# A change to a kernel

A Trainium2 kernel in raw Bass. Each change is traced through the code before it is run; then its result is given, and at the end why.

## The inputs

From the reference program:

~~~python
D_MODEL = 1024
BATCH = 1
SEQ = 256
DEPTH = 2
HEAD_DIM = 64
MLA_HEADS = D_MODEL // 2 // HEAD_DIM
MLA_NOPE = 64
MLA_ROPE = 32
MLA_QK = MLA_NOPE + MLA_ROPE
MLA_V = HEAD_DIM
Q_LORA = 3 * D_MODEL // 8
KV_LORA = D_MODEL // 4
ROPE_THETA = 10000.0
Q_BLOCK = 128
DIL_HEADS = D_MODEL // 2 // HEAD_DIM
DIL_HD = HEAD_DIM
DIL_PATTERNS = ((128, 1), (512, 4), (2048, 16))
DIL_Q_BLOCK = 64
N_BUCKETS = 32
MAX_DIST = 1024
MIX_WIDTH = MLA_HEADS * MLA_V + DIL_HEADS * DIL_HD
IN_SPLITS = (Q_LORA, KV_LORA, MLA_ROPE, DIL_HEADS * DIL_HD, DIL_HEADS * DIL_HD, DIL_HEADS * DIL_HD)
IN_WIDTH = sum(IN_SPLITS)
D_FF = 2816
CONV_W = 3
EPS = 1e-6
GRID_W = 64
CTX_LEN = 256
ATTN_W = D_MODEL // 2
N_Q_HEADS = ATTN_W // HEAD_DIM
N_KV_HEADS = max(1, N_Q_HEADS // 4)
GQA_GROUP = N_Q_HEADS // N_KV_HEADS
KV_W = N_KV_HEADS * HEAD_DIM
ROPE_AXIS_DIM = HEAD_DIM // 2
FOURIER_W = D_MODEL // 4
FOURIER_GROUPS = 4
FOURIER_GROUP_DIM = FOURIER_W // FOURIER_GROUPS
HYENA_BANDS = 16
def setup_inputs(seed=0):
    out = dict(first_inputs(seed))
    for name, value in second_inputs(seed + 1).items():
        if name != "x":
            out[name + "_2"] = value
    return out
def setup_inputs(seed=0):
    import zlib
    import numpy as np
    out = dict(_drawn_inputs(seed))
    spreads = {}
    factors = {'attn_norm': 7.655,
     'g_cq': 8.0,
     'g_ckv': 8.0,
     'g_mla_q': 8.0,
     'g_mla_k': 8.0,
     'g_dil_q': 8.0,
     'g_dil_k': 8.0,
     'conv_b': 5.238,
     'g_pre_mix_2': 3.54,
     'g_post_mix_2': 16.594,
     'g_post_ffn_2': 20.339,
     'g_q_2': 8.0,
     'g_k_2': 8.0,
     'b_hy_conv_2': 30.431,
     'hy_b1_2': 6.263,
     'hy_fr1_2': 8.0,
     'hy_b2_2': 4.174,
     'hy_fr2_2': 8.0,
     'b_ffn_conv_2': 7.129,
     'g_pre_ffn_2': 3.62}
    for name, (base, spread) in spreads.items():
        noise = np.random.default_rng([zlib.crc32(name.encode()), seed]).standard_normal(out[name].shape)
        drawn = base * np.exp(spread * noise) if base else spread * noise
        out[name] = jnp.asarray(drawn.astype(out[name].dtype))
    for name, factor in factors.items():
        out[name] = (out[name] * factor).astype(out[name].dtype)
    return out
~~~

## The kernel

This version passes the check below. Parts that the changes do not touch are left out, as marked.

~~~python
from contextlib import ExitStack
import numpy as np
import concourse.bass as bass
from concourse import mybir
F32 = mybir.dt.float32
I32 = mybir.dt.int32
FR = mybir.dt.float32r
ALU = mybir.AluOpType
ACT = mybir.ActivationFunctionType
AX_X = mybir.AxisListType.X
P = 128
SEQ, D, L = 256, 1024, 2
KD = D // P
NT = SEQ // P
HEADS, HD, MQK, ROPE = 8, 64, 96, 32
QL, KVL = 384, 256
# ... lines 17 to 33 left out
COLS = [("attn_norm", 16), ("ffn_norm", 16), ("g_cq", 6), ("g_ckv", 4), ("g_dil_q", 2), ("g_dil_k", 2),
# ... lines 35 to 38 left out
HALF = ("g_dil_q", "g_dil_k", "hy_b1_2", "hy_fr1_2", "hy_b2_2", "hy_fr2_2")
COL = {}
_at = 0
for _n, _r in COLS:
    COL[_n] = _at
    _at += _r
NCOLS = _at
NGRP = (NCOLS + P - 1) // P
def constants():
# ... lines 48 to 77 left out
    hot = np.zeros((33, 512))
    hot[buck, np.arange(512)] = 1.0
    cnt = (n <= 64) * 1 + ((n % 4 == 0) & (n <= 256)) * 1 + ((n % 16 == 0) & (n <= 1024)) * 1
    hot[32] = np.where(cnt > 0, np.log(np.maximum(cnt, 1)), -1e30)
# ... lines 82 to 89 left out
def build(nc, A, out, known):
    ctx = ExitStack()
    def sb(name, shape, dt=F32):
# ... lines 93 to 95 left out
    with ctx:
# ... lines 97 to 102 left out
        colp = sb("colp", [P, NGRP * P])
# ... lines 104 to 107 left out
        ss = sb("ss", [P, 64])
        rr = sb("rr", [P, 64])
# ... lines 110 to 115 left out
        posi = sb("posi", [P, 2], mybir.dt.int32)
        posf = sb("posf", [P, 2])
        csil = sb("csil", [P, 2, 8])
# ... lines 119 to 125 left out
        def w_at(off, *shape):
            n = int(np.prod(shape))
            v = W[:, off:off + n]
            names = "abcde"[:len(shape)]
            return v.rearrange("p (%s) -> p %s" % (" ".join(names), " ".join(names)),
                               **{c: s for c, s in zip(names[:-1], shape[:-1])}) if len(shape) > 1 else v
# ... lines 132 to 139 left out
        stage = w_at(8192, NGRP, P)
        toep = w_at(0, HEADS, TOEP)
        rcs = w_at(3072, 2, NT, 16)
# ... lines 143 to 176 left out
        V_full = sem("V_full")
        V_free = sem("V_free")
# ... lines 179 to 182 left out
        cond_silu = sem("cond_silu")
# ... lines 184 to 196 left out
        latent_norm = sem("latent_norm")
        mla_heads = sem("mla_heads")
        modulation_ready = sem("modulation_ready")
        ones_written = sem("ones_written")
# ... lines 201 to 203 left out
        rope_in = sem("rope_in")
        row_max = sem("row_max")
        rows_in = sem("rows_in")
        rows_normalised = sem("rows_normalised")
        silu_done = sem("silu_done")
        sine_arg = sem("sine_arg")
        sine_done = sem("sine_done")
        sum_of_squares = sem("sum_of_squares")
        table_in = sem("table_in")
        table_out = sem("table_out")
        table_spread = sem("table_spread")
        vector_step = sem("vector_step")
        x_in = sem("x_in")
# ... lines 217 to 236 left out
        def mark(cat, *key, by=1):
            count[cat] = count.get(cat, 0) + by
            marks[(cat,) + key] = count[cat]
            if cat in ("V_free", "S_free"):
                marks[(cat,) + key] = marks[("n", cat[0]) + key] + 1
            return by
        def at(cat, *key):
            return known.get((cat,) + key, 1)
        def bank(kind, *key):
            n = known.get(("n", kind) + key, 0)
            return (PSV if kind == "V" else PSS)[:, n % 4, :]
# ... lines 248 to 251 left out
        lat = view(S2, 3200, NT, QL + KVL)
# ... lines 253 to 260 left out
        def col(name, k, rows=P):
# ... lines 262 to 295 left out
        def add_ffn(wu, wd, ph):
            first_piece[ph, "up"] = len(pieces)
            for j in range(NJ):
                add_tiles(kt_cols(wu, j * P, P), kt_cols(wu, DFF + j * P, P))
            first_piece[ph, "down"] = len(pieces)
            for j in range(0, NJ, 2):
                r = wd[j * P:(j + 2) * P, :].rearrange("(k p) n -> p k n", p=P)
                halves = [(slice(k, k + 1), slice(0, D)) for k in range(2)]
                add_split(2, D, [(halves[k], r[:, k:k + 1, :]) for k in range(2)], halves)
        MOD1 = [{"start": [], "latent": [0], "heads": [1, 2], "ffn": [3, 4]},
                {"start": [5, 6], "latent": [7], "heads": [8, 9], "ffn": [10, 11]}]
        MOD2 = [{"start": [0, 1], "heads": [2], "ffn": [3, 4, 5, 6, 7], "end": [8, 9, 10, 11]},
                {"start": [], "heads": [], "ffn": [], "end": []}]
        def add_mod(l, cs):
            for c in cs:
                for h in range(2):
                    add_raw(A["w_mod_2"][l, h * D // 2:(h + 1) * D // 2, :], 512 * c, 512)
        for l in range(L):
            ph = ("b1", l)
            wi = A["w_in"][l]
            add_mod(0, MOD1[l]["start"])
# ... lines 317 to 320 left out
            add_mod(0, MOD1[l]["latent"])
            for c in range(2):
                add_raw(A["w_uq"][l], 384 * c, 384)
# ... lines 324 to 329 left out
        for l in range(L):
# ... lines 331 to 341 left out
            add_mod(1, MOD2[l]["ffn"])
            add_ffn(A["w_up_2"][l], A["w_down_2"][l], ph)
            add_mod(1, MOD2[l]["end"])
        def slot_view(i):
            kin, n, _ = chunks[i]
            return ring[:, i % SLOTS, 0:kin * n].rearrange("p (k n) -> p k n", k=kin)
        def piece_views(p):
            i, (ks, cs), _ = pieces[p]
            k, n = ks.stop - ks.start, cs.stop - cs.start
            hi, lo = (t[:, p % PIECES, 0:k * n].rearrange("p (k n) -> p k n", k=k) for t in (wH, wL))
            return slot_view(i)[:, ks, cs], hi, lo
        def same_section(p, q):
            while pieces[q][2] != pieces[p][2]:
                q -= 1
            return q
        relb = ones33[0:33, 0:HEADS]
        hot = w_at(12032, 512)[0:33, :]
        tabrow = w_at(17792, 512)[0:HEADS, :]
        invf = w_at(12544, 16)
        sarg = view(S2, 0, 2, NT, 16)
        sar2 = view(S2, 64, 2, NT, 16)
        sar3 = view(S2, 128, 2, NT, 16)
        bands = {0: view(xs[:, 2:4, :].rearrange("p a b -> p (a b)"), 0, 5, TOEP), 5: w_at(16512, 3, TOEP)}
        flip = w_at(17664, P)
        H0 = 5376
# ... lines 367 to 431 left out
        def _(pe):
# ... lines 433 to 436 left out
            def open_(kind, *key):
                n = nth[kind]
                nth[kind] += 1
                marks[("n", kind) + key] = n
                if n >= 4:
                    pe.wait_ge(FREE[kind], n - 3)
                return (PSV if kind == "V" else PSS)[:, n % 4, :]
            def mm(o, a, b, start=True, stop=True):
                return pe.matmul(o, a, b, start=start, stop=stop, skip_group_check=True)
# ... lines 446 to 568 left out
            def hyena_filter(l, part):
                ph = ("filter", l)
                hw1, hw2, hw3 = hws[l]
                if part == 0:
                    pe.wait_ge(block2_in, at("block2_in", "all"))
                    mm(open_("V", ph, "h1")[0:64, 0:SEQ], hw1, zt).then_inc(V_full, mark("V_full", ph, "h1"))
                if part == 1:
                    pe.wait_ge(sine_done, at("sine_done", ph, 1))
                    mm(open_("V", ph, "h2")[0:64, 0:SEQ], hw2, h1[0:64, :]).then_inc(V_full, mark("V_full", ph, "h2"))
                if part == 2:
                    pe.wait_ge(sine_done, at("sine_done", ph, 2))
                    for t in range(NT):
                        mm(open_("V", ph, "h3", t), h2[0:64, t * P:(t + 1) * P], hw3).then_inc(V_full, mark("V_full", ph, "h3", t))
# ... lines 582 to 592 left out
            def ffn(ph, ntok, tiles, act):
                for j in range(NJ):
                    if ph == ("b1", L - 1) and j in FILTER_AT:
# ... lines 596 to 598 left out
                banks = [(t, h, "VS"[t % 2], open_("VS"[t % 2], ph, "down", t, h)) for t in tiles for h in range(2)]
# ... lines 600 to 604 left out
                    if j == NJ - 1:
                        ins.then_inc(FULL[kind], mark(kind + "_full", ph, "down", t, h))
            pe.wait_ge(ident_in, at("ident_in", "all"))
# ... lines 608 to 621 stand in the diff
                modulation(0, MOD1[l]["latent"])
                for kin, base, off in ((3, 0, 0), (2, 3, QL)):
                    for t in range(NT):
                        pe.wait_ge(latent_norm, at("latent_norm", ph, base, t))
                        transposes("VS"[t], (ph, "lat", base, t),
                                   [(lat[:, t, off + k * P:off + (k + 1) * P], slice(k * P, k * P + P)) for k in range(kin)])
                for base, kin, n in ((0, 3, 384), (3, 2, 512)):
                    pe.wait_ge(V_free, at("V_free", ph, "lat", base, 0))
                    pe.wait_ge(S_free, at("S_free", ph, "lat", base, 1))
                    for c in range(2):
                        if base == 0 or c == 0:
                            w = chunk()
                        project(latT[:, base:base + kin, :], w, n, range(NT), (ph, "lift", base, c), c0=n * c if base else 0)
# ... lines 635 to 649 left out
                if l == 0:
                    pe.wait_ge(table_spread, at("table_spread", "all"))
                    for h in range(HEADS):
                        src = bands[0][:, h, :] if h < 5 else bands[5][:, h - 5, :]
                        mm(open_("V", "band", h)[:, 0:TOEP], flip, src).then_inc(V_full, mark("V_full", "band", h))
# ... lines 655 to 662 left out
                have_features(ph + ("ffn",), range(NT))
                ffn(ph, SEQ, range(NT), act1)
            for l in range(L):
# ... lines 666 to 669 left out
                def gate_rows(which):
                    for v in range(nt // 2):
                        pe.wait_ge(gate_diag, at("gate_diag", ph, which, v))
                        for h in range(2):
                            b = open_("V", ph, "gate", which, v, h)
# ... lines 675 to 683 stand in the diff
                for m in range(6):
                    tile_split(ntok, ph, "hy", m)
                wf = chunk()
                for s in range(nt // 2):
                    for t in range(NT):
                        pe.wait_ge(FREE["VS"[t]], at("VS"[t] + "_free", ph, "kvf", 2 * s + t))
                    for f in range(2):
                        b = open_("S", ph, "fl", s, f)
                        accum(b[:, :], [(ft[:, 2 * s + t, f * P:(f + 1) * P], foul[:, t, :]) for t in range(NT)], "S", (ph, "fl", s, f))
                    pe.wait_ge(S_free, at("S_free", ph, "fl", s, 1))
                    b = open_("S", ph, "fd", s)
# ... lines 695 to 734 left out
                modulation(1, MOD2[l]["ffn"])
                to_features(ph + ("ffn",), range(nt))
                gate_rows(1)
# ... lines 738 to 748 stand in the diff
                    if who == "pe":
                        sp.wait_ge(used, n)
                    else:
                        sp.wait_ge(piece_split, n)
                v = slot_view(i)
                for (ks, cs), src in parts:
                    sp.dma_start(v[:, ks, cs], src).then_inc(loaded[i % SLOTS], 16)
        def ffn_products(gp, ph, ntok, act):
            def product(j):
                gp.wait_ge(silu_done, at("silu_done", ph, j))
                if j == 0 and ph[0] == "b1":
# ... lines 760 to 781 left out
        def _(gp):
            def load(o, i, cat, *key):
                gp.dma_start(o, i).then_inc(SEM[cat], mark(cat, *key, by=16))
            gp.memset(ones[:, :], 1.0).then_inc(ones_written, mark("ones_written", "all"))
            gp.memset(ones33[:, :], 1.0).then_inc(ones_written, mark("ones_written", "all"))
            gp.memset(stage[:, NGRP - 1, :], 0.0).then_inc(ones_written, mark("ones_written", "all"))
            gp.wait_ge(ones_written, at("ones_written", "all"))
# ... lines 789 to 795 left out
            for l in range(L):
                if l:
                    gp.wait_ge(mla_heads, at("mla_heads", ("b1", l - 1)))
                for j, nm in enumerate(("g_mla_q", "g_mla_k")):
                    load(gq1[:, j, :], A[nm][l:l + 1, :].to_broadcast([P, MQK]), "gain1_in", l)
                if l == 0:
                    gp.wait_ge(V_free, at("V_free", "table"))
                    load(tab_dram, tabrow, "table_out", "all")
                    gp.wait_ge(table_out, at("table_out", "all"))
# ... lines 805 to 807 left out
                if l == L - 1:
                    gp.wait_ge(V_free, at("V_free", ("b1", l), "out", 1, 1))
# ... lines 810 to 815 left out
                    for t in range(NT):
                        load(xs[:, 2 + t, :], A["ctx_2"][0, t * P:(t + 1) * P, :], "block2_in", "all")
                    for f in range(L):
                        for j, nm in enumerate(("g_q_2", "g_k_2")):
                            load(gq2[:, f, j, :], A[nm][f:f + 1, :].to_broadcast([P, HD]), "block2_in", "all")
                ffn_products(gp, ("b1", l), SEQ, act1)
            for l in range(L):
                ffn_products(gp, ("b2", l), SEQ if l == L - 1 else 512, act2)
            gp.wait_ge(residual_updated, at("residual_updated", ("b2", L - 1), "ffn", 1))
            for t in range(NT):
                load(out[0, t * P:(t + 1) * P, :], xs[:, t, :], "out_stored", "all")
            gp.wait_ge(out_stored, at("out_stored", "all"))
        @block.vector
        def _(v):
            steps = [0]
            newest = [V_free, 1]
            def step():
                steps[0] += 1
                mark("vector_step", steps[0])
                return 1
            def told(cat, *key):
                by = mark(cat, *key)
                newest[0], newest[1] = SEM[cat], marks[(cat,) + key]
                return by
            def wrap(x, k, r):
                v.tensor_scalar(k, x, INV2PI, MAGIC, ALU.mult, ALU.add).then_inc(vector_step, step())
                v.wait_ge(vector_step, steps[0])
                v.tensor_scalar(k, k, MAGIC, None, ALU.subtract).then_inc(vector_step, step())
                v.wait_ge(vector_step, steps[0])
                src = x
                for c in (C1, C2, C3):
                    v.scalar_tensor_tensor(r, k, -c, src, ALU.mult, ALU.add).then_inc(vector_step, step())
                    v.wait_ge(vector_step, steps[0])
                    src = r
                return v.tensor_scalar(r, r, PI_IN, -PI_IN, ALU.min, ALU.max)
            def rms(dst, sums, n, scale=None):
                v.wait_ge(newest[0], newest[1])
                v.wait_ge(vector_step, steps[0])
                x, y, t = nwt[0:P, 0, 0:size(dst)], dst, nwt[0:P, 1, 0:size(dst)]
                if len(dst.shape) == 3:
                    x, t = (a.rearrange("p (t h) -> p t h", h=dst.shape[2]) for a in (x, t))
                v.tensor_scalar(x, sums, n * EPS, None, ALU.add).then_inc(vector_step, step())
                v.wait_ge(vector_step, steps[0])
                v.tensor_scalar(t.bitcast(I32), x.bitcast(I32), 1, None, ALU.logical_shift_right).then_inc(vector_step, step())
                v.wait_ge(vector_step, steps[0])
                v.tensor_scalar(y.bitcast(I32), t.bitcast(I32), -1.0, 1597463007.0, ALU.mult, ALU.add).then_inc(vector_step, step())
                v.wait_ge(vector_step, steps[0])
                for _ in range(3):
                    v.tensor_tensor(t, y, y, ALU.mult).then_inc(vector_step, step())
                    v.wait_ge(vector_step, steps[0])
                    v.scalar_tensor_tensor(t, t, -0.5, x, ALU.mult, ALU.mult).then_inc(vector_step, step())
                    v.wait_ge(vector_step, steps[0])
                    v.scalar_tensor_tensor(y, t, 1.5, y, ALU.add, ALU.mult).then_inc(vector_step, step())
                    v.wait_ge(vector_step, steps[0])
                if scale is not None:
                    v.tensor_scalar(dst, dst, scale, None, ALU.mult).then_inc(vector_step, step())
                    v.wait_ge(vector_step, steps[0])
# ... lines 873 to 881 left out
            def split_out(dst, src, cat, *key):
                k, c = dst
                v.tensor_copy(hH[:, k, c], src).then_inc(vector_step, step())
                v.wait_ge(vector_step, steps[0])
                return v.tensor_tensor(hL[:, k, c], src, hH[:, k, c].bitcast(F32), ALU.subtract).then_inc(SEM[cat], told(cat, *key))
            def to_features(ph, tiles, gain, shift=None, mod=(0, ()), before=None):
                tiles = list(tiles)
                for i in range(len(tiles) + 2):
                    if i < len(tiles):
                        t = tiles[i]
                        if before:
                            before(t)
# ... lines 894 to 899 stand in the diff
                        t = tiles[i - 1]
                        if i >= 3:
                            v.wait_ge(feat_split, at("feat_split", ph, tiles[i - 3]))
                        v.wait_ge(V_full, at("V_full", ph, "hT", t))
                        b = bank("V", ph, "hT", t)
                        for k in range(4):
                            o, src = raw_h[:, t % 2, k, :], b[:, k * P:(k + 1) * P]
                            if shift:
                                ins = v.tensor_scalar(o, src, gain(k, t), shift(k, t), ALU.mult, ALU.add)
                            else:
                                ins = v.tensor_scalar(o, src, gain(k, t), None, ALU.mult)
# ... lines 911 to 916 left out
            def add_down(ph):
                def add(t):
                    if t >= NT:
                        return
                    for h in range(2):
# ... lines 922 to 924 left out
                        v.tensor_tensor(x, x, b[:, :], ALU.add).then_inc(FREE["VS"[t]], told("VS"[t] + "_free", ph, "down", t, h))
                return add
            def attention(ph, units):
                n = len(units)
                for i in range(n + 4):
                    if i < n:
                        u = units[i]
                        g = u["nseg"]
                        if u["bias"] is not None:
# ... lines 934 to 939 left out
                            src = sc(i)
                        else:
                            v.wait_ge(S_full, at("S_full", ph, "score", i))
                            src = bank("S", ph, "score", i)
# ... lines 944 to 978 left out
                        v.tensor_copy(mrow[:, :], bank("V", "modrow", l, cs[i])[0:2, :]).then_inc(V_free, told("V_free", "modrow", l, cs[i]))
# ... lines 980 to 982 left out
                    v.tensor_tensor(modc[:, l, :, 4 * c:4 * c + 4], bank("V", "modcol", l, c)[:, 0:8].rearrange("p (m v) -> p v m", v=2),
                                    colp[:, m:m + 4].unsqueeze(1).to_broadcast([P, 2, 4]), ALU.add).then_inc(V_free, told("V_free", "modcol", l, c))
            def hyena_filter(l, part):
                ph = ("filter", l)
                if part < 2:
# ... lines 988 to 990 left out
                    v.tensor_scalar(ha[0:64, :], bank("V", ph, h)[0:64, 0:SEQ], col(bn, l, 64), col(fn, l, 64),
                                    ALU.add, ALU.mult).then_inc(V_free, told("V_free", ph, h))
                    v.wait_ge(V_free, at("V_free", ph, h))
                    wrap(ha[0:64, :], hk[0:64, :], ha[0:64, :]).then_inc(sine_arg, told("sine_arg", ph, part + 1))
                if part == 2:
                    v.wait_ge(block2_in, at("block2_in", "all"))
                    for t in range(NT):
                        v.wait_ge(V_full, at("V_full", ph, "h3", t))
                        v.tensor_tensor(hfil[:, t, :], bank("V", ph, "h3", t), decay[:, t, :], ALU.mult).then_inc(V_free, told("V_free", ph, "h3", t))
                    v.wait_ge(V_free, at("V_free", ph, "h3", 1))
                    v.tensor_tensor(hsum[:, :, :], hfil[:, :, 0:HYW], hfil[:, :, HYW:512], ALU.add).then_inc(vector_step, step())
                    v.tensor_tensor(hdif[:, :, :], hfil[:, :, 0:HYW], hfil[:, :, HYW:512], ALU.subtract).then_inc(vector_step, step())
# ... lines 1003 to 1013 left out
                        v.tensor_copy(KFL[l][:, f_, :, :], bank("V", ph, "KF", f_).rearrange("p (r c) -> p r c", r=2)).then_inc(V_free, told("V_free", ph, "KF", f_))
            def ffn_taps(ph, ntok, wname, l):
                for j in range(NJ):
# ... lines 1017 to 1019 left out
                    for g in range(2):
# ... lines 1021 to 1025 left out
                        taps(b[g], cbuf(2 * j + g)[:, 0:ntok], ntok, col(wname, l * 132 + u), None, True).then_inc(vector_step, step())
# ... lines 1027 to 1030 left out
                        taps(b[g], cbuf(2 * j + g)[:, 0:ntok], ntok, None, col(wname, l * 132 + 88 + u), False).then_inc(V_free, told("V_free", ph, "up", j, g))
            def rotate(x1, x2, c, s, tmp):
                v.tensor_tensor(tmp[0], x1, c, ALU.mult)
                v.tensor_tensor(tmp[1], x2, s, ALU.mult)
                v.tensor_tensor(tmp[2], x2, c, ALU.mult)
                v.tensor_tensor(tmp[3], x1, s, ALU.mult).then_inc(vector_step, step())
# ... lines 1037 to 1067 stand in the diff
                v.tensor_copy(lat[:, 0, 0:QL], b[:, 0:QL]).then_inc(V_free, told("V_free", ph, "in", 0, 0))
                splits_to(first_piece[ph, "in", 1] + 3)
                v.wait_ge(V_full, at("V_full", ph, "in", 1, 0))
                b = bank("V", ph, "in", 1, 0)
                v.tensor_copy(lat[:, 0, QL:QL + KVL], b[:, 0:KVL])
                v.tensor_copy(qk[:, 0, 8:16, 64:96], b[:, KVL:KVL + ROPE].unsqueeze(1).to_broadcast([P, 8, ROPE])).then_inc(V_free, told("V_free", ph, "in", 1, 0))
                for c in range(3):
                    splits_to(first_piece[ph, "in", 2 + c] + 3)
                    v.wait_ge(V_full, at("V_full", ph, "in", 2 + c, 0))
                    b = bank("V", ph, "in", 2 + c, 0)
# ... lines 1078 to 1089 stand in the diff
                    b = bank("V", ph, "lat", base, 0)
                    for k in range(kin):
                        ins = v.tensor_scalar(latT[:, base + k, 0:P], b[:, k * P:(k + 1) * P], col(nm, l * kin + k), None, ALU.mult)
                    ins.then_inc(V_free, told("V_free", ph, "lat", base, 0))
# ... lines 1094 to 1096 left out
                    v.tensor_copy(qk[:, 0, 4 * c:4 * c + 4, :], b[:, 0:384].rearrange("p (h d) -> p h d", h=4)).then_inc(V_free, told("V_free", ph, "lift", 0, c, 0))
# ... lines 1098 to 1101 left out
                    v.tensor_copy(vh[:, 0, 4 * c:4 * c + 4, :], bh[:, :, 64:128]).then_inc(V_free, told("V_free", ph, "lift", 3, c, 0))
                v.wait_ge(head_squares, at("head_squares", ph, "dil"))
                v.tensor_reduce(hr[:, 0:32].rearrange("p (k h) -> p k h", k=8), sqd.rearrange("p k (h d) -> p k h d", h=4),
                                    AX_X, ALU.add).then_inc(vector_step, step())
# ... lines 1106 to 1108 left out
                v.tensor_scalar(hk_, hk_, float(np.sqrt(HD)), None, ALU.mult).then_inc(vector_step, step())
# ... lines 1110 to 1114 left out
                v.wait_ge(newest[0], newest[1])
                v.wait_ge(vector_step, steps[0])
                v.tensor_reduce(hr[:, 0:32], sq_heads.rearrange("p (h d) -> p h d", h=32), AX_X, ALU.add).then_inc(vector_step, step())
                v.wait_ge(vector_step, steps[0])
                rms(hr[:, 0:32], hr[:, 0:32], MQK)
                v.tensor_scalar(hk_, hk_, float(np.sqrt(MQK)), None, ALU.mult).then_inc(vector_step, step())
                v.wait_ge(vector_step, steps[0])
                v.tensor_tensor(x, x, hr[:, 0:32].unsqueeze(2).to_broadcast([P, 32, MQK]), ALU.mult).then_inc(vector_step, step())
                v.wait_ge(vector_step, steps[0])
                v.wait_ge(gain1_in, at("gain1_in", l))
                for j in range(2):
                    x = qk[:, :, 8 * j:8 * j + 8, :]
                    v.tensor_tensor(x, x, gq1[:, j, :].unsqueeze(1).unsqueeze(1).to_broadcast([P, NT, 8, MQK]), ALU.mult).then_inc(vector_step, step())
                v.wait_ge(vector_step, steps[0])
                v.wait_ge(sine_done, at("sine_done", "rope"))
# ... lines 1130 to 1148 left out
                        v.tensor_copy(toep[:, h, :], bank("V", "band", h)[:, 0:TOEP]).then_inc(V_free, told("V_free", "band", h))
                attention(ph, units1)
                for c in range(2):
                    splits_to(first_piece[ph, "out", c] + 3, 0 if c else 2)
                    for t in range(NT if c == 0 else 0):
# ... lines 1154 to 1156 left out
                        v.tensor_tensor(x, x, b[:, :], ALU.add).then_inc(V_free, told("V_free", ph, "out", c, t))
                def add_out(t):
                    v.wait_ge(V_full, at("V_full", ph, "out", 1, t))
                    x = xs[:, t, 512:D]
                    v.tensor_tensor(x, x, bank("V", ph, "out", 1, t), ALU.add).then_inc(V_free, told("V_free", ph, "out", 1, t))
# ... lines 1162 to 1165 left out
            for l in range(L):
# ... lines 1167 to 1170 left out
                if l == 0:
                    v.wait_ge(block2_in, at("block2_in", "all"))
# ... lines 1173 to 1175 left out
                for w, (pre, post) in enumerate((("g_pre_mix_2", "g_post_mix_2"), ("g_pre_ffn_2", "g_post_ffn_2"))):
                    gcols = [colp[:, COL[n] + 8 * l:COL[n] + 8 * l + 8].unsqueeze(1).to_broadcast([P, 2, 8]) for n in (pre, post)]
                    v.scalar_tensor_tensor(modg[:, w, :, :], modc[:, l, :, 24 * w + 8:24 * w + 16], 1.0, gcols[0], ALU.add, ALU.mult).then_inc(vector_step, step())
                    v.tensor_tensor(gac[:, w, :, :], modc[:, l, :, 24 * w + 16:24 * w + 24], gcols[1], ALU.mult).then_inc(vector_step, step())
                v.wait_ge(vector_step, steps[0])
                v.tensor_copy(posf[:, 0:1], modg[:, 0, 0, 0:1]).then_inc(modulation_ready, told("modulation_ready", ph))
                v.wait_ge(vector_step, steps[0])
                def gate_rows(w):
                    for s in range(nt // 2):
                        if s:
                            v.wait_ge(V_full, at("V_full", ph, "gate", w, s - 1, 1))
                        for k in range(KD):
                            ins = v.tensor_scalar(diag[:, k, :], ident[:, :], gac[:, w, s, k:k + 1], None, ALU.mult)
                        ins.then_inc(gate_diag, told("gate_diag", ph, w, s))
                        for h in range(2):
                            v.wait_ge(V_full, at("V_full", ph, "gate", w, s, h))
                            b = bank("V", ph, "gate", w, s, h)
                            v.tensor_copy(gg[:, s, h * 512:(h + 1) * 512], b[:, :]).then_inc(V_free, told("V_free", ph, "gate", w, s, h))
                def post(stage_, tiles):
                    for t in tiles:
                        v.wait_ge(sum_of_squares, at("sum_of_squares", ph, "post", stage_, t))
                        rms(rr[:, 4 + t:5 + t], ss[:, 4 + t:5 + t], D, SQD)
# ... lines 1198 to 1206 stand in the diff
                    b = bank("V", ph, "q", t)
                    v.tensor_copy(bqk[:, t, 0:8, :].rearrange("p (j g) d -> p g j d", g=2),
                                       b[:, :].rearrange("p (g j d) -> p g j d", g=2, d=HD)).then_inc(V_free, told("V_free", ph, "q", t))
# ... lines 1210 to 1218 left out
                for m in range(6):
# ... lines 1220 to 1224 left out
                    taps(b, c, ntok, col("w_hy_conv_2", 18 * l + m), None, True).then_inc(vector_step, step())
# ... lines 1226 to 1233 left out
                for t0, t1, h0, h1_ in parts:
                    n, nh = t1 - t0, h1_ - h0
                    h_ = hr[:, 0:40].rearrange("p (t h) -> p t h", t=4)[:, t0:t1, h0:h1_]
                    v.tensor_reduce(h_, sqb[:, t0:t1, h0:h1_, :], AX_X, ALU.add).then_inc(vector_step, step())
# ... lines 1238 to 1240 left out
                    v.tensor_scalar(hk_, hk_, float(np.sqrt(HD)), None, ALU.mult).then_inc(vector_step, step())
                    v.wait_ge(vector_step, steps[0])
                    x = bqk[:, t0:t1, h0:h1_, :]
                    v.tensor_tensor(x, x, h_.unsqueeze(3).to_broadcast([P, n, nh, HD]), ALU.mult).then_inc(vector_step, step())
# ... lines 1245 to 1268 left out
                    v.tensor_copy(uT.rearrange("p t c -> p (t c)"), b[:, :]).then_inc(V_free, told("V_free", ph, "uT", s))
# ... lines 1270 to 1298 left out
                    v.tensor_copy(bqT[:, 0:4, t * P:(t + 1) * P], b[:, :].rearrange("p (k n) -> p k n", k=4)).then_inc(V_free, told("V_free", ph, "bqT", t))
# ... lines 1300 to 1306 left out
                            v.tensor_copy(mixo[:, t, c * 512:(c + 1) * 512], b[:, :]).then_inc(V_free, told("V_free", ph, "out", c, t))
# ... lines 1308 to 1319 left out
                        v.tensor_copy(mixo[:, t, h * 512:(h + 1) * 512], b[:, :]).then_inc(V_free, told("V_free", ph, "down", t, h))
# ... lines 1321 to 1324 left out
        def _(ac):
# ... lines 1326 to 1363 left out
            def attention(ph, units):
                n = len(units)
                for i in range(n + 2):
                    if i < n:
# ... lines 1368 to 1371 left out
                        src = sc(i)
                        if u["bias"] is None:
                            ac.wait_ge(S_full, at("S_full", ph, "score", i))
                            src = bank("S", ph, "score", i)
# ... lines 1376 to 1390 left out
            def ffn_centre(ph, ntok, wname, bname, l):
                for j in range(NJ + 1):
                    if ph == ("b1", L - 1) and j - 1 in FILTER_AT:
                        f, part = FILTER_AT[j - 1]
                        if part < 2:
                            ac.wait_ge(sine_arg, at("sine_arg", ("filter", f), part + 1))
                            ac.activation((h1, h2)[part][0:64, :], ha[0:64, :], ACT.Sin).then_inc(sine_done, mark("sine_done", ("filter", f), part + 1))
# ... lines 1398 to 1408 left out
                            ac.activation(cbuf(2 * j + g)[:, 0:ntok], b[:, 0:ntok], ACT.Identity,
                                              scale=col(wname, l * 132 + 44 + u), bias=col(bname, l * 44 + u)).then_inc(centre_tap, mark("centre_tap", ph, j, g))
                    if j >= 1:
# ... lines 1412 to 1443 stand in the diff
                copy(lat[:, 1, 0:QL], b[:, 0:QL]).then_inc(S_free, mark("S_free", ph, "in", 0, 1))
                splits_to(first_piece[ph, "in", 1] + 3)
                ac.wait_ge(S_full, at("S_full", ph, "in", 1, 1))
                b = bank("S", ph, "in", 1, 1)
                copy(lat[:, 1, QL:QL + KVL], b[:, 0:KVL])
# ... lines 1449 to 1455 left out
                for base, off, n in ((0, 0, QL), (3, QL, KVL)):
                    for t in range(NT):
                        ac.wait_ge(FREE["VS"[t]], at("VS"[t] + "_free", ph, "in", 1 if base else 0, t))
# ... lines 1459 to 1462 left out
                for kin, base, nm in ((3, 0, "g_cq"), (2, 3, "g_ckv")):
                    ac.wait_ge(S_full, at("S_full", ph, "lat", base, 1))
# ... lines 1465 to 1467 left out
                    ins.then_inc(S_free, mark("S_free", ph, "lat", base, 1))
# ... lines 1469 to 1581 left out
def kernel(**inputs):
# ... lines 1583 to 1588 left out
    for _ in range(2):
        nc = _bacc.Bacc("TRN2", target_bir_lowering=False, num_devices=1)
        A = {n[3:]: nc.dram_tensor(n, a.shape, mybir.dt.from_np(a.dtype), kind="ExternalInput").ap() for n, a in arrays.items()}
# ... lines 1592 to 1595 left out
~~~

## The check

Each version is built for the chip and then run in the instruction-level simulator with its race detector on. The run must end, and the outputs must be finite and agree with the reference within bounds. A version can fail by a data race, a semaphore race, a deadlock, NaN or inf, wrong values, a read of memory that it has not written, or a refusal by the build. The simulator fills memory that was never written with NaN and refuses most reads of bytes that still belong to an earlier tile.

## Change 1, to the kernel above

~~~diff
--- before.py
+++ after.py
@@ -608,14 +608,15 @@
             pe.wait_ge(rows_in, at("rows_in", "all"))
             for g in range(0, NGRP, 4):
                 transposes("V", ("cols", g), [(stage[:, g + k, :], slice(k * P, k * P + P)) for k in range(min(4, NGRP - g))])
-            pe.wait_ge(table_in, at("table_in", "all"))
-            pe.wait_ge(ones_written, at("ones_written", "all"))
-            ins = mm(open_("V", "table")[0:HEADS, 0:512], relb, hot)
-            ins.then_inc(V_full, mark("V_full", "table"))
             for l in range(L):
                 ph = ("b1", l)
                 modulation(0, MOD1[l]["start"])
                 to_features(ph + ("mix",), range(NT))
+                if l == 0:
+                    pe.wait_ge(table_in, at("table_in", "all"))
+                    pe.wait_ge(ones_written, at("ones_written", "all"))
+                    ins = mm(open_("V", "table")[0:HEADS, 0:512], relb, hot)
+                    ins.then_inc(V_full, mark("V_full", "table"))
                 have_features(ph + ("mix",), range(NT))
                 for i, n in enumerate((QL, KVL + ROPE, 512, 512, 512)):
                     project_split(range(NT), [n] * NT, (ph, "in", i))
@@ -675,9 +676,9 @@
                             for k in range(4):
                                 ins = mm(b[:, k * P:(k + 1) * P], ones[:, :], diag[:, 4 * h + k, :])
                             ins.then_inc(V_full, mark("V_full", ph, "gate", which, v, h))
-                gate_rows(0)
                 modulation(1, MOD2[l]["start"])
                 to_features(ph + ("mix",), range(4))
+                gate_rows(0)
                 have_features(ph + ("mix",), range(4))
                 project_split(range(nt), [512] * nt, (ph, "q"))
                 project_split(range(4), [512] * nt + [256] * (4 - nt), (ph, "kvf"))
@@ -738,11 +739,28 @@
                 have_features(ph + ("ffn",), range(nt))
                 ffn(ph, ntok, range(nt), act2)
                 modulation(1, MOD2[l]["end"])
+        def parameter_rows(eng, half):
+            eng.wait_ge(ones_written, at("ones_written", "all"))
+            n = 0
+            for name, rows in COLS:
+                dims = " ".join("abc"[:len(A[name].shape)])
+                w = 64 if name in HALF else P
+                src = A[name].rearrange(f"{dims} -> ({dims})").rearrange("(r n) -> r n", n=w)
+                r = 0
+                while r < rows:
+                    g, p0 = divmod(COL[name] + r, P)
+                    k = min(rows - r, P - p0)
+                    for c in range(0, P, w):
+                        n += 1
+                        if n % 2 == half:
+                            eng.dma_start(stage[p0:p0 + k, g, c:c + w], src[r:r + k, :]).then_inc(rows_in, mark("rows_in", "all", by=16))
+                    r += k
         @block.sync
         def _(sp):
             sp.dma_start(xs[:, 0, :], A["x"][0, 0:P, :]).then_inc(x_in, mark("x_in", "all", by=16))
             sp.dma_start(xs[:, 1, :], A["x"][0, P:SEQ, :]).then_inc(x_in, mark("x_in", "all", by=16))
             sp.dma_start(ident[:, :], A["k_ident"]).then_inc(ident_in, mark("ident_in", "all", by=16))
+            parameter_rows(sp, 0)
             for i, (kin, n, parts) in enumerate(chunks):
                 if i >= SLOTS:
                     who, n = freed[i - SLOTS]
@@ -894,6 +912,8 @@
                         v.wait_ge(sum_of_squares, at("sum_of_squares", ph, t))
                         rms(rr[:, t:t + 1], ss[:, t:t + 1], D)
                         v.tensor_scalar(xn[:, t % 2, :], xs[:, t, :], rr[:, t:t + 1], SQD, ALU.mult, ALU.mult).then_inc(rows_normalised, told("rows_normalised", ph, t))
+                    if i == 1 and ph == ("b1", 0, "mix"):
+                        columns()
                     if i == 1:
                         modulation(*mod)
                     if 1 <= i <= len(tiles):
@@ -1037,31 +1057,35 @@
                 v.wait_ge(vector_step, steps[0])
                 v.tensor_tensor(x1, tmp[0], tmp[1], ALU.subtract).then_inc(vector_step, step())
                 return v.tensor_tensor(x2, tmp[2], tmp[3], ALU.add)
-            for g in range(0, NGRP, 4):
-                n = min(4, NGRP - g) * P
-                v.wait_ge(V_full, at("V_full", "cols", g))
-                v.tensor_copy(colp[:, g * P:g * P + n], bank("V", "cols", g)[:, 0:n]).then_inc(V_free, told("V_free", "cols", g))
-            v.wait_ge(V_full, at("V_full", "table"))
-            v.tensor_copy(tabrow, bank("V", "table")[0:HEADS, :]).then_inc(V_free, told("V_free", "table"))
-            v.wait_ge(rope_in, at("rope_in", "all"))
-            v.tensor_copy(posf[:, :], posi[:, :]).then_inc(vector_step, step())
-            v.wait_ge(vector_step, steps[0])
-            for t in range(NT):
-                v.tensor_scalar(sar2[:, 0, t, :], invf, posf[:, t:t + 1], None, ALU.mult).then_inc(vector_step, step())
-            v.wait_ge(vector_step, steps[0])
-            f = "p a b -> p (a b)"
-            wrap(sar2[:, 0, :, :].rearrange(f), sar3[:, 0, :, :].rearrange(f), sarg[:, 1, :, :].rearrange(f)).then_inc(vector_step, step())
-            v.wait_ge(vector_step, steps[0])
-            v.tensor_scalar(sarg[:, 0, :, :], sarg[:, 1, :, :], 0.5, None, ALU.mult).then_inc(sine_arg, told("sine_arg", "rope"))
-            v.wait_ge(sine_done, at("sine_done", "rope"))
-            v.tensor_tensor(rcs[:, 0, :, :], rcs[:, 0, :, :], rcs[:, 0, :, :], ALU.mult).then_inc(vector_step, step())
-            v.wait_ge(vector_step, steps[0])
-            v.tensor_scalar(rcs[:, 0, :, :], rcs[:, 0, :, :], -2.0, 1.0, ALU.mult, ALU.add).then_inc(vector_step, step())
+            def columns(*_):
+                for g in range(0, NGRP, 4):
+                    n = min(4, NGRP - g) * P
+                    v.wait_ge(V_full, at("V_full", "cols", g))
+                    v.tensor_copy(colp[:, g * P:g * P + n], bank("V", "cols", g)[:, 0:n]).then_inc(V_free, told("V_free", "cols", g))
+            def table_and_angles():
+                v.wait_ge(V_full, at("V_full", "table"))
+                v.tensor_copy(tabrow, bank("V", "table")[0:HEADS, :]).then_inc(V_free, told("V_free", "table"))
+                v.wait_ge(rope_in, at("rope_in", "all"))
+                v.tensor_copy(posf[:, :], posi[:, :]).then_inc(vector_step, step())
+                v.wait_ge(vector_step, steps[0])
+                for t in range(NT):
+                    v.tensor_scalar(sar2[:, 0, t, :], invf, posf[:, t:t + 1], None, ALU.mult).then_inc(vector_step, step())
+                v.wait_ge(vector_step, steps[0])
+                f = "p a b -> p (a b)"
+                wrap(sar2[:, 0, :, :].rearrange(f), sar3[:, 0, :, :].rearrange(f), sarg[:, 1, :, :].rearrange(f)).then_inc(vector_step, step())
+                v.wait_ge(vector_step, steps[0])
+                v.tensor_scalar(sarg[:, 0, :, :], sarg[:, 1, :, :], 0.5, None, ALU.mult).then_inc(sine_arg, told("sine_arg", "rope"))
+                v.wait_ge(sine_done, at("sine_done", "rope"))
+                v.tensor_tensor(rcs[:, 0, :, :], rcs[:, 0, :, :], rcs[:, 0, :, :], ALU.mult).then_inc(vector_step, step())
+                v.wait_ge(vector_step, steps[0])
+                v.tensor_scalar(rcs[:, 0, :, :], rcs[:, 0, :, :], -2.0, 1.0, ALU.mult, ALU.add).then_inc(vector_step, step())
             v.wait_ge(x_in, at("x_in", "all"))
             for l in range(L):
                 ph = ("b1", l)
                 to_features(ph + ("mix",), range(NT), lambda k, t: col("attn_norm", l * 8 + k), mod=(0, MOD1[l]["start"]),
                             before=add_down(("b1", l - 1)) if l else None)
+                if l == 0:
+                    table_and_angles()
                 splits_to(first_piece[ph, "in", 0] + 3)
                 v.wait_ge(V_full, at("V_full", ph, "in", 0, 0))
                 b = bank("V", ph, "in", 0, 0)
@@ -1078,12 +1102,12 @@
                     o = (dqk[:, 0, 0:8, :], dqk[:, 0, 8:16, :], dvh[:, 0, :, :])[c]
                     v.tensor_copy(o, b[:, :].rearrange("p (h d) -> p h d", h=8)).then_inc(V_free, told("V_free", ph, "in", 2 + c, 0))
                 for base, off, n in ((0, 0, QL), (3, QL, KVL)):
+                    c = 8 + (2 if base else 0)
+                    v.wait_ge(sum_of_squares, at("sum_of_squares", ph, "lat", base, 1))
+                    rms(rr[:, c:c + 2], ss[:, c:c + 2], n)
                     for t in range(NT):
-                        v.wait_ge(sum_of_squares, at("sum_of_squares", ph, "lat", base, t))
-                        c = 8 + (2 if base else 0) + t
-                        rms(rr[:, c:c + 1], ss[:, c:c + 1], n)
                         x = lat[:, t, off:off + n]
-                        v.tensor_scalar(x, x, rr[:, c:c + 1], float(np.sqrt(n)), ALU.mult, ALU.mult).then_inc(latent_norm, told("latent_norm", ph, base, t))
+                        v.tensor_scalar(x, x, rr[:, c + t:c + t + 1], float(np.sqrt(n)), ALU.mult, ALU.mult).then_inc(latent_norm, told("latent_norm", ph, base, t))
                 modulation(0, MOD1[l]["latent"])
                 for kin, base, nm in ((3, 0, "g_cq"), (2, 3, "g_ckv")):
                     v.wait_ge(V_full, at("V_full", ph, "lat", base, 0))
@@ -1198,9 +1222,9 @@
                         v.scalar_tensor_tensor(mixo[:, t, :], mixo[:, t, :], rr[:, 4 + t:5 + t], gg[:, t // 2, :], ALU.mult, ALU.mult).then_inc(vector_step, step())
                         v.wait_ge(vector_step, steps[0])
                         v.tensor_tensor(xs[:, t, :], xs[:, t, :], mixo[:, t, :], ALU.add).then_inc(residual_updated, told("residual_updated", ph, stage_, t))
-                gate_rows(0)
                 to_features(ph + ("mix",), range(4), lambda k, t: modg[:, 0, t // 2, k:k + 1],
                             lambda k, t: modc[:, l, t // 2, k:k + 1], (1, MOD2[l]["start"]))
+                gate_rows(0)
                 splits_to(first_piece[ph, "q"] + 3)
                 for t in range(0, nt, 2):
                     v.wait_ge(V_full, at("V_full", ph, "q", t))
@@ -1412,32 +1436,21 @@
                         ac.wait_ge(V_free, at("V_free", ph, "up", j - 1, 1))
                         o = cbuf(2 * (j - 1))[:, 0:ntok]
                         ac.activation(o, o, ACT.Silu).then_inc(silu_done, mark("silu_done", ph, j - 1))
-            ac.wait_ge(ones_written, at("ones_written", "all"))
-            for name, rows in COLS:
-                dims = " ".join("abc"[:len(A[name].shape)])
-                w = 64 if name in HALF else P
-                src = A[name].rearrange(f"{dims} -> ({dims})").rearrange("(r n) -> r n", n=w)
-                r = 0
-                while r < rows:
-                    g, p0 = divmod(COL[name] + r, P)
-                    k = min(rows - r, P - p0)
-                    for c in range(0, P, w):
-                        ac.dma_start(stage[p0:p0 + k, g, c:c + w], src[r:r + k, :]).then_inc(rows_in, mark("rows_in", "all", by=16))
-                    r += k
-            ac.wait_ge(V_free, at("V_free", "cols", 4))
-            ac.activation(csil[:, :, :].rearrange("p a b -> p (a b)"), colp[:, COL["c_2"]:COL["c_2"] + 16], ACT.Silu).then_inc(cond_silu, mark("cond_silu", "all"))
-            ac.wait_ge(sine_arg, at("sine_arg", "rope"))
-            ac.activation(rcs[:, :, :, :].rearrange("p a b c -> p (a b c)"), sarg.rearrange("p a b c -> p (a b c)"), ACT.Sin).then_inc(sine_done, mark("sine_done", "rope"))
+            parameter_rows(ac, 1)
             ac.wait_ge(x_in, at("x_in", "all"))
             for l in range(L):
                 ph = ("b1", l)
                 for t in range(NT):
                     if l:
                         ac.wait_ge(FREE["VS"[t]], at("VS"[t] + "_free", ("b1", l - 1), "down", t, 1))
-                    elif t == 0:
-                        ac.wait_ge(sine_done, at("sine_done", "rope"))
                     sumsq(xs[:, t, :], D, t, ph + ("mix",), t)
+                if l == 0:
+                    ac.wait_ge(V_free, at("V_free", "cols", 4))
+                    ac.activation(csil[:, :, :].rearrange("p a b -> p (a b)"), colp[:, COL["c_2"]:COL["c_2"] + 16], ACT.Silu).then_inc(cond_silu, mark("cond_silu", "all"))
                 to_features(ph + ("mix",), range(NT), lambda k, t: col("attn_norm", l * 8 + k))
+                if l == 0:
+                    ac.wait_ge(sine_arg, at("sine_arg", "rope"))
+                    ac.activation(rcs[:, :, :, :].rearrange("p a b c -> p (a b c)"), sarg.rearrange("p a b c -> p (a b c)"), ACT.Sin).then_inc(sine_done, mark("sine_done", "rope"))
                 splits_to(first_piece[ph, "in", 0] + 3)
                 ac.wait_ge(S_full, at("S_full", ph, "in", 0, 1))
                 b = bank("S", ph, "in", 0, 1)
~~~

### Trace

1. Hunks in diff order.
 - PE: the `table` matmul moves from before the layer loop to after `to_features` at `l == 0`; V bank numbering shifts.
 - PE block 2: `gate_rows(0)` moves behind `to_features`.
 - SP: new `parameter_rows(eng, half)`; SP issues half of the row loads into `stage`, counted on `rows_in`.
 - DVE `to_features`: `columns()` is called at `i == 1` for `("b1", 0, "mix")`; it writes `colp`.
 - DVE prologue: becomes `columns` and `table_and_angles`; the latter runs after the first `to_features`.
 - DVE latent norm: one `rms` over two columns of `rr`/`ss`.
 - DVE block 2: `gate_rows(0)` moves as on PE.
 - ACT: keeps half of the loads; `csil` and the rope sine move later, and the `sine_done` wait before `sumsq` goes.

2. V bank order. On PE, `cols 0` takes n=0 and `cols 4` n=1. `MOD1[0]["start"]` is `[]`, so the features of tiles 0 and 1 take n=2 and n=3, and `table` n=4, which waits `V_free >= 1`. On DVE the frees come as `columns` (1, 2), then tile 0 at `i = 1` (3), tile 1 at `i = 2` (4), then `table` (5). `mark` sets a key's value to n+1, and both orders agree. Bank 0 is reused by `table` only after the `cols 0` copy. This is consistent.

3. Can `rows_in` be met by different increments? `n % 2 == half` gives each load to exactly one of SP and ACT, and each adds 16. PE waits `at("rows_in", "all")`, the cumulative total after both queues have marked, as `known` carries it. Only the full total satisfies it, so arrival order across queues does not matter. Both queues wait `ones_written` first, so the `memset` of the last `stage` group precedes the loads. Each load writes its own rows and columns. Closed by the total.

4. Is there a cycle at the start? DVE waits `sum_of_squares` for tiles 0 and 1. ACT issues its loads, waits `x_in` (two SP transfers at the head of that queue) and runs both `sumsq`. DVE then reaches `columns`, which waits for PE, which waits for rows already issued. ACT waits `V_free` of `cols 4`, which DVE gives before its first feature wait. Later, ACT waits `sine_arg` after its own `to_features`; DVE reaches `table_and_angles` after its own. PE issues `table` before `have_features`, and gp waits for the table free, which follows. No cycle appears in the printed lines.

5. The lost `sine_done` wait before `sumsq`. Could a `sumsq` scratch write hit `sarg`? The body of `sumsq` is not printed. The first sums now finish before DVE passes `sum_of_squares`, hence before `sar2` and `sarg` are written. The next latent sum waits the free of `("in", 0, 0)`, which DVE increments after its own `v.wait_ge(sine_done, ...)`. Both sides are ordered.

6. Who orders `colp` with its first DVE reader? The writers are in `columns`: `v.tensor_copy(colp[...], bank("V", "cols", g)...)`, with increments `V_free` to 1 and 2. At `i = 1` the order on DVE is: `rms` and `xn` for tile 1, then `columns()`, then `modulation(0, [])`, then the wait on `V_full` for tile 0's features, then `v.tensor_scalar(o, src, gain(k, t), None, ALU.mult)`. For this phase `gain` is `col("attn_norm", k)`, at `COL["attn_norm"] = 0`, so columns 0 to 3 of `colp`, group 0, written by the first copy.

7. Does anything wait for that copy? `told` sets `newest` to `V_free` 2, and `rms` would wait on it, but tile 1's `rms` stands before `columns` and no further `rms` runs inside this loop (at `i = 2` there are only two tiles). `modulation` has an empty list; the printed `mrow` copy sits inside its indexed loop. Some of its remaining lines are left out, and no printed one waits for `cols`.

8. Does the wait on `V_full` of tile 0 carry the ordering through PE? PE's feature bank is n=2, and `open_` waits on `FREE` only when `n >= 4`. The transposes need `rows_normalised` of tile 0, given before `columns`. PE's `cols` products only precede the DVE copies. So this wait may already be met before either copy has completed. ACT has its own `ac.wait_ge(V_free, at("V_free", "cols", 4))`, but it signals nothing that DVE waits on here.

9. Is DVE issue order enough? The Trainium skill, on VectorE, says that the drain between operations does not make a same-engine read-after-write safe, and that a per-partition scalar operand written by the preceding operation is read stale. It adds that one intervening operation removed the staleness in the measurement; here the `cols 4` copy intervenes between the group 0 copy and the read. That is a measurement on silicon, not a semaphore order. The kernel puts `v.wait_ge(vector_step, ...)` between dependent DVE operations in `wrap` and `rms`, and waits its own `V_free` before `wrap` in `hyena_filter`. The old version had many such waits between the `colp` copies and the gain read: every `vector_step` wait in the angle code, then `rms`'s wait on `newest`. All of those now stand after the read or before the write. The pair is unordered for a race detector.

10. Latent `rms`. `c` is 8 or 10, the slice `c:c+2`, `size(dst)` 2. ACT makes the sums for t=0 and t=1 in order, so the wait on t=1 covers both and ACT's `lat[:, 1]` copy. `told` order per tile is unchanged. Legal and ordered.

11. Block 2 `gate_rows(0)`. PE order is modulation, features, gates; DVE runs modulation inside `to_features` at `i == 1`, then the features, then the gates. Bank numbers agree. `gac` is followed by `vector_step` waits before `to_features`. `diag`'s previous PE readers are covered by `V_full` waits, and PE waits `gate_diag` only after all features are issued, so no cycle forms.

12. Weighing. The bank, load and latent changes close. What stays open is the read of `colp[:, 0:4]` by the gain multiply right after `columns()`, with no semaphore wait behind the copy. It is present on every schedule and comes in the first tile, so it would be met first, as a report of a data race. A wait hidden in the unprinted part of `modulation` or a detector that accepts queue order would turn it into a pass. The forecast is a data race.

Verdict before the run: it fails with a data race (chance of passing: 24 in 100).

### Result

The version deadlocked.

~~~text
DeadlockException: Deadlock detected!
simulate(): machine quiescent with 42 timeline(s) still parked — deadlock:
  core 0 I-10154: parked on SemWait { wait: SyncWait { sync_type: semaphore, id: 105, ant_name: Some("piece_split"), wait_mode: sem_ge_imm, wait_value: Some(2), wait_reg: None }, receive_overhead_ns: 0 }
  core 0 I-10870: parked on SemWait { wait: SyncWait { sync_type: semaphore, id: 108, ant_name: Some("V_free"), wait_mode: sem_ge_imm, wait_value: Some(5), wait_reg: None }, receive_overhead_ns: 8 }
  core 0 I-11585: parked on SemWait { wait: SyncWait { sync_type: semaphore, id: 108, ant_name: Some("V_free"), wait_mode: sem_ge_imm, wait_value: Some(1), wait_reg: None }, receive_overhead_ns: 11 }
  core 0 I-16098: parked on SemWait { wait: SyncWait { sync_type: semaphore, id: 108, ant_name: Some("V_free"), wait_mode: sem_ge_imm, wait_value: Some(2), wait_reg: None }, receive_overhead_ns: 8 }
  core 0 I-63: parked on SemWait { wait: SyncWait { sync_type: semaphore, id: 137, ant_name: Some("rows_normalised"), wait_mode: sem_ge_imm, wait_value: Some(1), wait_reg: None }, receive_overhead_ns: 29 }
[cut]
~~~

## Trying a fix

The message, cut at its end, shows I-11585 parked on `V_free` 1. On DVE, `newest = [V_free, 1]` makes the first `rms` wait for that count, which only `columns()` gives. The change calls `columns()` at `i == 1`, after that `rms`, so DVE waits for itself. PE I-63 then lacks `rows_normalised` 1, ACT `V_free` 2 (`cols 4`), Pool `V_free` 5 (`table`), and SP likely sits at `piece_split` 2 behind them. The repair needs a first value of `newest` already reached: the `x_in` total, awaited before the loop. Moving `columns()` back would undo the overlap. The same move leaves the first gain read of `colp` with no wait after the copy, as step 7 found; one wait at the end of `columns` supplies it.

~~~diff
--- before.py
+++ after.py
@@ -847,5 +847,5 @@
         def _(v):
             steps = [0]
-            newest = [V_free, 1]
+            newest = [x_in, at("x_in", "all")]
             def step():
                 steps[0] += 1
@@ -1063,4 +1063,5 @@
                     v.wait_ge(V_full, at("V_full", "cols", g))
                     v.tensor_copy(colp[:, g * P:g * P + n], bank("V", "cols", g)[:, 0:n]).then_inc(V_free, told("V_free", "cols", g))
+                v.wait_ge(newest[0], newest[1])
             def table_and_angles():
                 v.wait_ge(V_full, at("V_full", "table"))
~~~

The first `rms` now waits for two finished loads, so tile 0 and tile 1 are normalised before `columns()`. Its new wait asks for `V_free` 2, which its own two copies give, and no count changes. The deadlock hid everything after it: unprinted scratch of `sumsq` and `to_features` may share bytes with the later angle and table buffers. The printed bank and semaphore orders agree, so a pass is more likely than not. Chance of passing: 77 in 100.

The patched version failed with a data race.

~~~text
RaceCondition: Single-core race (core 0)
WRITE(W) without proper synchronization with prior op READ(W) which is PE instruction #25, but this WRITE is only synchronized with PE instructions through #12.
Prior Instruction I-83 :  PE Matmult wait:S[V_free]>=1 out=[dt.float32@psv_set:[[2048, 8], [1, 512]]] in=[dt.float32@W_set+12032:[[18688, 33], [1, 512]], dt.float32@ones33_set:[[8, 33], [1, 8]]] start_tensor_calc=True stop_tensor_calc=True tile_size=(64, 32) tile_position=(0, 0)  update:S[V_full]++1
Current Instruction I-16101 : ACT Activation wait:S[S_full]>=1 out=[dt.float32@W_set+12032:[[18688, 128], [1, 128]]] in=[dt.float32@pss_set:[[2048, 128], [1, 128]], 0, dt.float32@colp_set+4:[[1024, 128], [1, 1]], 0] func=ActivationFunctionType.Copy 
~~~

### A second try, on top of the first

The first fault is gone: the run passes the start and shows a second fault that it hid. I-83, PE #25, is the `table` product reading `hot`, `W` from 12032, 512 columns. ACT I-16101 writes 128 columns at 12032 with gain `colp` 4: its share of `to_features`, ordered only behind PE #12. Change 1 moved the product behind PE's `to_features`, so features may overwrite `hot`. `invf`, at 12544, directly follows; features of tile 1 likely cover it, and `table_and_angles` reads it afterwards. The repair ends both reads before feature writes. The product returns before the loop, its copy follows `columns` to keep `V_free` order. The angles and their sine come before normalisation, but after both `sumsq`, whose scratch likely shares `sarg`. The remaining overlap stays.

~~~diff
--- before.py
+++ after.py
@@ -609,13 +609,12 @@
             for g in range(0, NGRP, 4):
                 transposes("V", ("cols", g), [(stage[:, g + k, :], slice(k * P, k * P + P)) for k in range(min(4, NGRP - g))])
+            pe.wait_ge(table_in, at("table_in", "all"))
+            pe.wait_ge(ones_written, at("ones_written", "all"))
+            ins = mm(open_("V", "table")[0:HEADS, 0:512], relb, hot)
+            ins.then_inc(V_full, mark("V_full", "table"))
             for l in range(L):
                 ph = ("b1", l)
                 modulation(0, MOD1[l]["start"])
                 to_features(ph + ("mix",), range(NT))
-                if l == 0:
-                    pe.wait_ge(table_in, at("table_in", "all"))
-                    pe.wait_ge(ones_written, at("ones_written", "all"))
-                    ins = mm(open_("V", "table")[0:HEADS, 0:512], relb, hot)
-                    ins.then_inc(V_full, mark("V_full", "table"))
                 have_features(ph + ("mix",), range(NT))
                 for i, n in enumerate((QL, KVL + ROPE, 512, 512, 512)):
@@ -1064,7 +1063,8 @@
                     v.tensor_copy(colp[:, g * P:g * P + n], bank("V", "cols", g)[:, 0:n]).then_inc(V_free, told("V_free", "cols", g))
                 v.wait_ge(newest[0], newest[1])
-            def table_and_angles():
                 v.wait_ge(V_full, at("V_full", "table"))
                 v.tensor_copy(tabrow, bank("V", "table")[0:HEADS, :]).then_inc(V_free, told("V_free", "table"))
+            def angles():
+                v.wait_ge(sum_of_squares, at("sum_of_squares", ("b1", 0, "mix"), 1))
                 v.wait_ge(rope_in, at("rope_in", "all"))
                 v.tensor_copy(posf[:, :], posi[:, :]).then_inc(vector_step, step())
@@ -1084,8 +1084,8 @@
             for l in range(L):
                 ph = ("b1", l)
+                if l == 0:
+                    angles()
                 to_features(ph + ("mix",), range(NT), lambda k, t: col("attn_norm", l * 8 + k), mod=(0, MOD1[l]["start"]),
                             before=add_down(("b1", l - 1)) if l else None)
-                if l == 0:
-                    table_and_angles()
                 splits_to(first_piece[ph, "in", 0] + 3)
                 v.wait_ge(V_full, at("V_full", ph, "in", 0, 0))
@@ -1447,10 +1447,9 @@
                     sumsq(xs[:, t, :], D, t, ph + ("mix",), t)
                 if l == 0:
+                    ac.wait_ge(sine_arg, at("sine_arg", "rope"))
+                    ac.activation(rcs[:, :, :, :].rearrange("p a b c -> p (a b c)"), sarg.rearrange("p a b c -> p (a b c)"), ACT.Sin).then_inc(sine_done, mark("sine_done", "rope"))
                     ac.wait_ge(V_free, at("V_free", "cols", 4))
                     ac.activation(csil[:, :, :].rearrange("p a b -> p (a b)"), colp[:, COL["c_2"]:COL["c_2"] + 16], ACT.Silu).then_inc(cond_silu, mark("cond_silu", "all"))
                 to_features(ph + ("mix",), range(NT), lambda k, t: col("attn_norm", l * 8 + k))
-                if l == 0:
-                    ac.wait_ge(sine_arg, at("sine_arg", "rope"))
-                    ac.activation(rcs[:, :, :, :].rearrange("p a b c -> p (a b c)"), sarg.rearrange("p a b c -> p (a b c)"), ACT.Sin).then_inc(sine_done, mark("sine_done", "rope"))
                 splits_to(first_piece[ph, "in", 0] + 3)
                 ac.wait_ge(S_full, at("S_full", ph, "in", 0, 1))
~~~

`S_full` of the first features now comes after the `table` product on PE, so ACT cannot write `hot` early. Banks run `cols` 0 and 1, `table` 2, features 3 and 4, matching the order of frees on DVE. DVE waits for both sums, then ACT for `sine_arg`, so no cycle forms. Unprinted buffers and the later moves in block 2 have not yet been tested by a run; they are the main risk. Chance of passing: 77 in 100.

The patched version passed the check.

The run confirms that both reported faults are gone; the patched version was not run on a chip. It cures them, giving up the later `table` product and the later angle work. Moving the angles rests on guesses at left-out lines: that tile 1's features cover `invf`, and that `sumsq` scratch shares `sarg`. The wait on both sums may therefore be more order than needed. No run tested that move or the wait in `columns` alone.

## Why change 1 failed

The rule of the deadlock comes from the code: `rms` opens with `v.wait_ge(newest[0], newest[1])`, so whatever `newest` holds must be reachable without work behind that call. In the old order, `told` replaced the initial pair before the first `rms`, first at the `colp` copy for `cols` 0 and last at the `sine_arg` increment, so no `rms` waited on it.

The second fault follows from shared bytes: `hot` lies in `W`, which `to_features` fills later, so its last read must be ordered before that fill. The old order had this. TensorE issued the product before any feature transpose, so each later feature count carried the read with it. A full bank count orders the transposes that come before it, and says nothing of a product issued afterwards.

A chip would hang too at the first fault: nothing can raise that semaphore, and the Trainium skill's page on debugging hangs names unsatisfiable waits as a cause.

The trace in hindsight. Step 4 went wrong: "DVE then reaches `columns`, which waits for PE". It passed from `sum_of_squares` to `columns` without running the `rms` calls between them. Its close, "No cycle appears in the printed lines", was false too: the initial `newest`, the wait in `rms` and the later call of `columns()` are all printed. Step 7 knew that `rms` waits on `newest`, but only asked what `told` puts there later; the initial pair stood printed and was never read. Running `i == 0` by hand, with `V_free` at 0, would have shown the block. Step 2's matching bank order was right, but it does not show that the first free can be reached.

Step 2 also followed the moved `table` product through its banks alone. It did not ask what may overwrite its input `hot` once the product stands behind the features. Where the features are written is left out of the print, so the trace could only have marked this as open; the first try's run showed it.

Steps 6 to 9 named another fault, the `colp` read right after its copy. The change's own run did not get that far, and both tries carried a wait for it, so that race was never tested. Step 12's "would be met first" was false, since the deadlock comes before that read.

To carry over. When a block of setup work is moved later, find each helper that waits on a remembered "latest" semaphore, and check that its initial value can be reached before the helper's first call in the new order. Then check, for each buffer that the moved work reads, what else is written to those bytes before its new place.
